# A change to a kernel

A Trainium2 kernel in raw Bass. Each change is traced through the code before it is run; then its result is given, and at the end why.

## The inputs

From the reference program:

~~~python
D_MODEL = 2048
BATCH = 1
SEQ = 512
DEPTH = 1
MIX_WIDTH = D_MODEL
ATTN_WIDTH = MIX_WIDTH // 2
POOL_WIDTH = MIX_WIDTH - ATTN_WIDTH
HEAD_DIM = 64
N_ATTN_HEADS = ATTN_WIDTH // (2 * HEAD_DIM)
ROT_DIM = HEAD_DIM // 4
ROPE_THETA = 500000.0
POOL_WINDOWS = (2, 4, 8, 16)
N_POOL_GROUPS = len(POOL_WINDOWS)
POOL_GROUP = POOL_WIDTH // N_POOL_GROUPS
IN_WIDTH = 4 * ATTN_WIDTH + 2 * POOL_WIDTH
Q_BLOCK = 128
EPS = 1e-6
kernel_name = 'hybrid_diffattn_pool_block'
_drawn_inputs = setup_inputs
def setup_inputs(seed: int = 0) -> dict:
    key = jax.random.key(seed)
    ks = jax.random.split(key, 14)
    nrm = jax.random.normal
    f32 = jnp.float32
    x = nrm(ks[0], (BATCH, SEQ, D_MODEL), f32)
    norm_w = 1.0 + 0.02 * nrm(ks[1], (DEPTH, D_MODEL), f32)
    w_in = nrm(ks[2], (DEPTH, D_MODEL, IN_WIDTH), f32) * D_MODEL ** -0.5
    q_norm_w = 1.0 + 0.02 * nrm(ks[3], (DEPTH, HEAD_DIM), f32)
    k_norm_w = 1.0 + 0.02 * nrm(ks[4], (DEPTH, HEAD_DIM), f32)
    lambda_q1 = 0.1 * nrm(ks[5], (DEPTH, HEAD_DIM), f32)
    lambda_k1 = 0.1 * nrm(ks[6], (DEPTH, HEAD_DIM), f32)
    lambda_q2 = 0.1 * nrm(ks[7], (DEPTH, HEAD_DIM), f32)
    lambda_k2 = 0.1 * nrm(ks[8], (DEPTH, HEAD_DIM), f32)
    subln_w = 1.0 + 0.02 * nrm(ks[9], (DEPTH, 2 * HEAD_DIM), f32)
    w_pool = nrm(ks[10], (DEPTH, N_POOL_GROUPS, POOL_GROUP, POOL_GROUP), f32) * POOL_GROUP ** -0.5
    pool_scale = 1.0 + 0.02 * nrm(ks[11], (DEPTH, POOL_WIDTH), f32)
    w_out = nrm(ks[12], (DEPTH, MIX_WIDTH, D_MODEL), f32) * MIX_WIDTH ** -0.5
    return {'x': x, 'norm_w': norm_w, 'w_in': w_in, 'q_norm_w': q_norm_w, 'k_norm_w': k_norm_w,
            'lambda_q1': lambda_q1, 'lambda_k1': lambda_k1, 'lambda_q2': lambda_q2, 'lambda_k2': lambda_k2,
            'subln_w': subln_w, 'w_pool': w_pool, 'pool_scale': pool_scale, 'w_out': w_out}
def setup_inputs(seed=0):
    import zlib
    import numpy as np
    out = dict(_drawn_inputs(seed))
    spreads = {}
    factors = {'norm_w': 3.41,
     'q_norm_w': 7.305,
     'k_norm_w': 8.0,
     'lambda_q1': 8.0,
     'lambda_q2': 3.2,
     'lambda_k2': 4.922,
     'subln_w': 8.0,
     'pool_scale': 8.0}
    for name, (base, spread) in spreads.items():
        noise = np.random.default_rng([zlib.crc32(name.encode()), seed]).standard_normal(out[name].shape)
        drawn = base * np.exp(spread * noise) if base else spread * noise
        out[name] = __import__('jax').numpy.asarray(drawn.astype(out[name].dtype))
    for name, factor in factors.items():
        out[name] = (out[name] * factor).astype(out[name].dtype)
    return out
~~~

## The kernel

This version passes the check below. Parts that the changes do not touch are left out, as marked.

~~~python
import math
from contextlib import ExitStack
import concourse.bass as bass
from concourse import mybir
F32 = mybir.dt.float32
F32R = mybir.dt.float32r
U8 = mybir.dt.uint8
ALU = mybir.AluOpType
ACT = mybir.ActivationFunctionType
AX_X = mybir.AxisListType.X
P = 128
HEAD_DIM = 64
N_WINDOWS = 4
EPS = 1e-6
LAMBDA_INIT = 0.2
PAD = 8
RAW_SLOTS = 4
W_SLOTS = 4
def hybrid_block(nc, x, norm_w, w_in, q_norm_w, k_norm_w, lq1, lk1, lq2, lk2, subln_w, w_pool,
                 pool_scale, w_out, identity, pair_ones, rope_cos, rope_sin, inv_count, out):
    SEQ, D = x.shape
    KT = D // P
    ST = SEQ // P
    A = w_in.shape[1] // 6
    GC = 256
    ROUNDS = A // GC
    UNITS, HALVES = 24, 48
    G_UNITS, G_HALVES = 4, 8
    IN_HALVES = ROUNDS * HALVES
    NC = 512
    KP = KT // 2
    SH = SEQ // 2
    HN = D // 2
    PASSES = 7
    P_HALVES = 2 * KP
    START = 1
    ITEMS = 2 * ST
    SCALE = 1.0 / math.sqrt(HEAD_DIM)
    XW = SEQ + 2 * PAD
    K, Q, V, GA, U, GP = range(6)
    COLUMNS = (A, 0, 2 * A, 3 * A, 4 * A, 5 * A)
    with ExitStack() as ctx:
        def sb(name, shape, dt=F32):
            return ctx.enter_context(nc.sbuf_tensor(name, shape, dt))
        def sem(name):
            return ctx.enter_context(nc.semaphore(name))
        ARENA = (2 * KT + KT) * SEQ * 4 + RAW_SLOTS * 4096 + 2 * W_SLOTS * 2048 + 3 * 8192 + 2 * 4096 + 2 * 8192 + 21120
        at0 = -(-nc.sbuf_base // 64) * 64
        sb("arena", [P, at0 - nc.sbuf_base + ARENA], U8)
        place = [at0]
        def fixed(name, shape, dt=F32, at=None):
            offset = place[0] if at is None else at
            size = 4
            for n in shape[1:]:
                size *= n
            if at is None:
                place[0] += size
            return nc.alloc_sbuf_tensor_at(name, shape, dt, offset=offset), offset
# ... lines 59 to 74 left out
        tall, _ = fixed("tall", [P, KP, HN], at=q_stack_at)
# ... lines 76 to 107 left out
        x_rstd = sb("x_rstd", [P, ST])
        row_max = sb("row_max", [P, 2])
        neg_max = sb("neg_max", [P, 2])
        row_sum = sb("row_sum", [P, 2])
        row_inv = sb("row_inv", [P, 2])
        coef = sb("coef", [P, 1])
        ps = ctx.enter_context(nc.psum_tensor("ps", [P, 8, 512], F32))
        S0, TB, OB = 4, 6, 7
        OUT_BANKS = ((0, 1, TB, OB), (2, 3, S0, S0 + 1))
        PASS_SET = (0, 1, 0, 1, 0, 1, 0)
        PASS_FRESH = (True, True, False, False, True, True, False)
        PASS_WIDE = (True, True, False, True, False, False, True)
        PASS_LANDED = (16, 16, 16, 32, 16, 48, 48)
        x_rows = mixed[:, :].rearrange("p (t n) -> p t n", t=ST)
        mixed_t = mixed[:, :].rearrange("p (k n) -> p k n", k=KT)
        def block_of(row, col, pair):
            return mixed_t[:, col * KP + 2 * pair:col * KP + 2 * pair + 2, row * SH:(row + 1) * SH]
        def sum_of(pair):
            return form_sum[:, 2 * pair:2 * pair + 2, :]
        def form_fp32(p, pair):
            return (block_of(0, 0, pair), sum_of(pair), block_of(0, 1, pair), sum_of(pair),
                    block_of(1, 0, pair), sum_of(pair), block_of(1, 1, pair))[p]
        def form_pair(split, p, pair):
            at = (p % 2) * (KP // 2) + pair
            return split[:, at, :].rearrange("p (j s) -> p j s", j=2)
        def form_tile(split, p, j, i):
            at = (p % 2) * (KP // 2) + j // 2
            return split[:, at, (j % 2) * SH + i * P:(j % 2) * SH + (i + 1) * P]
        def w_tile(p, j):
            if not PASS_WIDE[p]:
                return tall[:, j, :]
            return raw[:, j, :] if j < RAW_SLOTS else wide_b[:, j - RAW_SLOTS, :]
        def x_part(row, col, b):
            return (x_left, x_right)[col][:, row, b % 2, (b // 2) * NC:(b // 2 + 1) * NC]
        def corner_part(b):
            return corner[:, b % 2, (b // 2) * NC:(b // 2 + 1) * NC]
        norm_row = work[:, 0:D]
        norm_source = work[0:1, D:2 * D]
        def wk(i):
            return work[:, i * 2 * XW:(i + 1) * 2 * XW].rearrange("p (c n) -> p c n", c=2)[:, :, PAD:PAD + SEQ]
        def wk_cols(i, a, b):
            return work[:, i * 2 * XW:(i + 1) * 2 * XW].rearrange("p (c n) -> p c n", c=2)[:, :, a:b]
        def twice(t):
            return t[:, :].unsqueeze(1).to_broadcast([P, 2, SEQ])
# ... lines 152 to 162 left out
        w_hi_ready, w_lo_ready, w_used = sem("w_hi_ready"), sem("w_lo_ready"), sem("w_used")
# ... lines 164 to 172 left out
        head_done, head_normed, head_mixed = sem("head_done"), sem("head_normed"), sem("head_mixed")
        wp_hi_ready, wp_lo_ready = sem("wp_hi_ready"), sem("wp_lo_ready")
        diff_ready, diff_hi_ready, diff_lo_ready = sem("diff_ready"), sem("diff_hi_ready"), sem("diff_lo_ready")
        pool_done, pool_mixed = sem("pool_done"), sem("pool_mixed")
        form_summed, form_hi_ready, form_lo_ready = sem("form_summed"), sem("form_hi_ready"), sem("form_lo_ready")
        wide_in = [sem(f"wide_in{j}") for j in range(KP)]
        tall_in = [sem(f"tall_in{j}") for j in range(KP)]
        wide_added = [sem(f"wide_added{j}") for j in range(KP)]
        tall_added = [sem(f"tall_added{j}") for j in range(KP)]
        x_part_in = [sem(f"x_part_in{i}") for i in range(4)]
        bank_done, first_copied, bank_read = sem("bank_done"), sem("first_copied"), sem("bank_read")
        x_summed, out_stored = sem("x_summed"), sem("out_stored")
# ... lines 185 to 187 left out
        out_tiles = out.rearrange("(t p) n -> p t n", p=P)
        def w_block(row, col, j):
            return w_out_rows[:, row * KP + j, col * HN:(col + 1) * HN]
        def x_block(tensor, row, col):
            return tensor[:, 2 * row:2 * row + 2, col * HN:(col + 1) * HN]
        def p_halves(p, j, part):
            return IN_HALVES + P_HALVES * p + 2 * j + part + 1
        def wait_bank(engine, p, b):
            if b % 2 == 0:
                engine.wait_ge(bank_done, 2 * p + b // 2 + 1)
            else:
                engine.wait_ge(w_used, p_halves(p, KP - 1, b // 2))
        block = ctx.enter_context(nc.Block())
        @block.sync
        def _(sp):
            for t in range(ST):
                sp.dma_start(x_rows[:, t, :], x_tiles[:, t, :]).then_inc(x_in[t], 16)
            def load_in(unit, rnd):
                g, j = divmod(unit, G_UNITS)
                sp.dma_start(raw[:, unit % RAW_SLOTS, :].rearrange("p (k n) -> p k n", k=4),
                             w_in_rows[:, 4 * j:4 * j + 4, bass.ds(rnd * GC + COLUMNS[g], GC)]
                             ).then_inc(raw_in[unit % RAW_SLOTS], 16)
            def load_wide(j):
                sp.dma_start(w_tile(0, j), w_block(0, 0, j)).then_inc(wide_in[j], 16)
            def load_tall(j, row, col):
                sp.dma_start(tall[:, j, :], w_block(row, col, j)).then_inc(tall_in[j], 16)
            def load_x(row, col):
                sp.dma_start((x_left, x_right)[col][:, row], x_block(x_tiles, row, col)
                             ).then_inc(x_part_in[2 * row + col], 16)
            def store(row, col, p):
                sp.wait_ge(bank_read, 4 * p)
                sp.dma_start(x_block(out_tiles, row, col), (x_left, x_right)[col][:, row]).then_inc(out_stored, 16)
            for unit in range(RAW_SLOTS):
                load_in(unit, 0)
            for dst, src in ((ones_pair[:, :], pair_ones), (cos_t[:, :], rope_cos),
                             (sin_t[:, :], rope_sin), (sw[:, :], subln_w),
                             (qw[0:64, :], q_norm_w), (qw[64:128, :], q_norm_w),
                             (kw[0:64, :], k_norm_w), (kw[64:128, :], k_norm_w)):
                sp.dma_start(dst, src).then_inc(const_in, 16)
            for n, src in enumerate((lq1, lq2, lk1, lk2)):
                sp.dma_start(lam_in[:, n, :], src.to_broadcast([P, HEAD_DIM])).then_inc(lam_loaded, 16)
            def swap_halves(unit, rnd):
                if unit == 11:
                    sp.wait_ge(q_low_ready, rnd * 2 + 2)
                    sp.dma_start(q_stack[64:128, 0].bitcast(F32), q_low[0:64].bitcast(F32)).then_inc(q_moved, 16)
                    sp.dma_start(q_stack[0:64, 1].bitcast(F32), q_low[64:128].bitcast(F32)).then_inc(q_moved, 16)
                if unit == 10:
                    sp.wait_ge(qk_hi_ready, rnd * 4 + 2)
                    sp.dma_start(kh_twice[64:128, 0].bitcast(F32), kh_twice[0:64, 0].bitcast(F32)).then_inc(k_moved, 16)
                    sp.dma_start(kh_twice[0:64, 1].bitcast(F32), kh_twice[64:128, 1].bitcast(F32)).then_inc(k_moved, 16)
                    sp.wait_ge(k_low_ready, rnd * 2 + 2)
                    sp.dma_start(kl_twice[64:128, 0].bitcast(F32), kl_twice[0:64, 0].bitcast(F32)).then_inc(k_moved, 16)
                    sp.dma_start(kl_twice[0:64, 1].bitcast(F32), kl_twice[64:128, 1].bitcast(F32)).then_inc(k_moved, 16)
            with sp.Fori(0, ROUNDS - 1) as r:
                for unit in range(UNITS):
                    sp.wait_ge(w_lo_ready, r * HALVES + 2 * unit + 2)
                    nxt = unit + RAW_SLOTS
                    if nxt < UNITS:
                        load_in(nxt, r)
                    else:
                        load_in(nxt - UNITS, r + 1)
                    swap_halves(unit, r)
            r = ROUNDS - 1
            for unit in range(UNITS):
                sp.wait_ge(w_lo_ready, r * HALVES + 2 * unit + 2)
                nxt = unit + RAW_SLOTS
                if nxt < UNITS:
                    load_in(nxt, r)
                else:
                    load_wide(nxt - UNITS)
                swap_halves(unit, r)
            sp.wait_ge(head_done, ROUNDS * 2)
            for j in range(RAW_SLOTS, KP):
                load_wide(j)
            sp.wait_ge(pool_done, ROUNDS)
            sp.wait_ge(w_used, IN_HALVES)
            for p in range(PASSES):
                for j in range(KP):
                    if p == 0 or p == 1:
                        if j % 2 == 1:
                            sp.wait_ge(w_lo_ready, p_halves(p, j, 1))
                            load_tall(4 * p + j // 2, 1, 0)
                        if j == 2:
                            load_x(1 - p, 0)
                        if p == 1 and j == 6:
                            load_x(1, 1)
                    if p == 2:
                        sp.wait_ge(w_lo_ready, p_halves(p, j, 1))
                        load_tall(j, 0, 1)
                    if p == 3 and j == 0:
                        load_x(0, 1)
                    if p == 3 and j == 2:
                        store(0, 0, 2)
                    if p == 4:
                        sp.wait_ge(w_lo_ready, p_halves(p, j, 1))
                        load_tall(j, 1, 1)
                    if p == 5 and j == 2:
                        store(1, 1, 4)
                    if p == 6 and j == 2:
                        store(0, 1, 5)
            for b in range(4):
                sp.wait_ge(bank_read, 4 * (PASSES - 2) + b + 1)
                i, part = b % 2, b // 2
                sp.dma_start(out_tiles[:, 2 + i, part * NC:(part + 1) * NC], x_part(1, 0, b)).then_inc(out_stored, 16)
            sp.wait_ge(out_stored, 16 * 7)
        @block.gpsimd
        def _(pool):
            pool.wait_ge(norm_row_in, 16)
            nc.gpsimd.partition_broadcast(norm_row, norm_source, P).then_inc(norm_spread, 1)
            def add_wide(p, j, row, col):
                pool.wait_ge(w_lo_ready, p_halves(p, j, 1))
                pool.dma_start(w_tile(0, j), w_block(row, col, j), accum_op=ALU.add).then_inc(wide_added[j], 16)
            for j in range(KP):
                add_wide(0, j, 0, 1)
                if j == 0:
                    pool.wait_ge(pool_mixed, ROUNDS * 2 + START)
                    pool.wait_ge(head_mixed, ROUNDS * 2 + START)
                if j % 2 == 0:
                    pair = j // 2
                    nc.gpsimd.tensor_tensor(sum_of(pair), block_of(1, 0, pair), block_of(1, 1, pair), ALU.subtract
                                            ).then_inc(form_summed, 1)
            for j in range(KP):
                add_wide(1, j, 1, 1)
            for pair in range(KP // 2):
                pool.wait_ge(form_lo_ready, KP // 2 + pair + 1)
                nc.gpsimd.tensor_tensor(sum_of(pair), block_of(0, 0, pair), sum_of(pair), ALU.subtract
                                        ).then_inc(form_summed, 1)
            for pair in range(KP // 2):
                nc.gpsimd.tensor_tensor(block_of(1, 0, pair), block_of(0, 0, pair), block_of(1, 0, pair), ALU.subtract
                                        ).then_inc(form_summed, 1)
            for j in range(KP):
                pool.wait_ge(tall_in[j], 32)
                pool.dma_start(tall[:, j, :], w_block(1, 1, j), accum_op=ALU.add).then_inc(tall_added[j], 16)
            for pair in range(KP // 2):
                pool.wait_ge(form_lo_ready, 3 * (KP // 2) + pair + 1)
                nc.gpsimd.tensor_tensor(sum_of(pair), block_of(0, 1, pair), sum_of(pair), ALU.subtract
                                        ).then_inc(form_summed, 1)
            for j in range(KP):
                add_wide(3, j, 1, 0)
            for row, col in ((1, 1), (0, 1), (1, 0)):
                pool.wait_ge(x_part_in[2 * row + col], 16)
                if (row, col) == (1, 0):
                    pool.wait_ge(bank_read, 4)
                for b in range(4):
                    pool.wait_ge(bank_read, 8 + b + 1)
                    nc.gpsimd.tensor_tensor(x_part(row, col, b), x_part(row, col, b), corner_part(b),
                                            ALU.subtract if row > col else ALU.add).then_inc(x_summed, 1)
        @block.tensor
        def _(pe):
            for t in range(ST):
                pe.wait_ge(x_normed, t + 1)
                if t == 0:
                    pe.wait_ge(ident_in, 16)
                for b in range(2):
                    if t >= 2:
                        pe.wait_ge(h_lo_ready, 2 * (t - 2) + b + 1)
                    bank = 4 * (t % 2) + 2 * b
                    for i in range(8):
                        last = nc.tensor.transpose(ps[:, bank + i // 4, (i % 4) * P:(i % 4 + 1) * P],
                                                   x_rows[:, t, (8 * b + i) * P:(8 * b + i + 1) * P],
                                                   ident[:, :])
                    last.then_inc(x_transposed, 1)
            def products(dst, pairs, first, final):
                for i, (lhs, rhs) in enumerate(pairs):
                    last = nc.tensor.matmul(dst, lhs, rhs, start=first and i == 0,
                                            stop=final and i == len(pairs) - 1, skip_group_check=True)
                return last
            with pe.Fori(0, ROUNDS) as r:
                for m in range(HALVES):
# ... lines 357 to 372 left out
                    for kk in range(2):
                        k = 2 * hk + kk
                        for c in range(2):
                            wcol = slice(kk * GC + c * P, kk * GC + (c + 1) * P)
                            products(ps[:, bank + c, :],
                                     [(w_hi[:, slot, wcol], h_hi[:, k, :]), (w_hi[:, slot, wcol], h_lo[:, k, :])],
                                     k == 0, False)
                    pe.wait_ge(w_lo_ready, r * HALVES + m + 1)
                    for kk in range(2):
                        k = 2 * hk + kk
# ... lines 383 to 387 left out
                    if m in (9, 17):
                        n = int(m == 17)
                        pe.wait_ge(squares_low_ready, r * 4 + n + 1)
                        if n == 0:
                            pe.wait_ge(pool_mixed, r * 2 + START)
                        else:
                            pe.wait_ge(qk_normed, r * 2 + 1)
# ... lines 395 to 445 left out
                    if m in (41, 45):
# ... lines 447 to 450 left out
                        products(ps[:, TB if h else S0, :], [(ones_all_r[:, :], hsq_hi), (ones_all_r[:, :], hsq_lo)],
                                 True, True).then_inc(squares_summed, 1)
                    if m == 47:
                        pe.wait_ge(diff_lo_ready, r + 1 + START)
# ... lines 455 to 462 left out
                                                k == 0, k == 1)
                        last.then_inc(pool_done, 1)
            pe.wait_ge(evacuated, ROUNDS * 4 - 1 + START)
            pe.wait_ge(rstd_ready, ROUNDS * 4 + START)
            pe.wait_ge(head_normed, ROUNDS * 2 + START)
            for h in range(PASSES * P_HALVES):
                p, hj = divmod(h, P_HALVES)
                j, part = divmod(hj, 2)
                slot = h % W_SLOTS
                if hj == 0 and p == 1:
                    pe.wait_ge(evacuated, ROUNDS * 4 + START)
                    pe.wait_ge(pool_mixed, ROUNDS * 2 + START)
                if j % 2 == 0 and part == 0:
                    pe.wait_ge(form_lo_ready, (KP // 2) * p + j // 2 + 1)
                pe.wait_ge(w_lo_ready, IN_HALVES + h + 1)
                for i in range(2):
                    b = 2 * part + i
                    bank = OUT_BANKS[PASS_SET[p]][b]
                    if j == 0 and p == 2:
                        pe.wait_ge(first_copied, b + 1)
                    if j == 0 and p >= 3:
                        pe.wait_ge(bank_read, 4 * (p - 3) + b + 1)
                    hi, lo = form_tile(h_hi, p, j, i), form_tile(h_lo, p, j, i)
                    last = products(ps[:, bank, :],
                                    [(hi, w_hi[:, slot, :]), (lo, w_hi[:, slot, :]), (hi, w_lo[:, slot, :])],
                                    j == 0 and PASS_FRESH[p], j == KP - 1)
                    if j == KP - 1 and i == 0:
                        last.then_inc(bank_done, 1)
                last.then_inc(w_used, 1)
        @block.scalar
        def _(act):
# ... lines 494 to 499 left out
            def x_high(t, b):
                act.wait_ge(x_transposed, 2 * t + b + 1)
                bank = 4 * (t % 2) + 2 * b
                nc.scalar.copy(h_hi[:, 8 * b:8 * b + 8, t * P:(t + 1) * P],
                               ps[:, bank:bank + 2, :].rearrange("p b (k s) -> p (b k) s", s=P)
                               ).then_inc(h_hi_ready, 1)
            def x_stats(t):
                act.wait_ge(x_in[t], 16)
                nc.scalar.activation(at_hi[:, :, :].rearrange("p t n -> p (t n)"), x_rows[:, t, :], ACT.Square,
                                     accum_out=x_ss[:, t:t + 1]).then_inc(x_squared, 1)
                act.wait_ge(x_squared, t + 1)
                nc.scalar.activation(x_rms[:, t:t + 1], x_ss[:, t:t + 1], ACT.Sqrt, bias=eps_t[:, :],
                                     scale=1.0 / D).then_inc(x_rms_ready, 1)
            def split_high(h, rnd, base=0, rounds=HALVES):
                unit, part = divmod(h, 2)
                if part == 0:
                    act.wait_ge(raw_in[unit % RAW_SLOTS],
                                (rnd * (rounds // 2 // RAW_SLOTS) + (base // 2 + unit) // RAW_SLOTS + 1) * 16)
                if h >= W_SLOTS or base:
                    act.wait_ge(w_used, rnd * rounds + base + h - W_SLOTS + 1)
                nc.scalar.copy(w_hi[:, h % W_SLOTS, :], raw[:, unit % RAW_SLOTS, part * 512:part * 512 + 512]
                               ).then_inc(w_hi_ready, 1)
# ... lines 522 to 535 left out
            def rstd(dst, src, width, count):
                act.wait_ge(squares_summed, count)
                nc.scalar.activation(dst, src, ACT.Ln, bias=eps_t[:, :], scale=1.0 / width).then_inc(log_ready, 1)
                act.wait_ge(log_ready, count)
                nc.scalar.activation(dst, dst, ACT.Exp, scale=-0.5).then_inc(rstd_ready, 1)
            def squares(full, high, src):
                nc.scalar.activation(full, src, ACT.Square).then_inc(squares_ready, 1)
                nc.scalar.activation(high, src, ACT.Square).then_inc(squares_ready, 1)
            def form_high(p, pair):
                if p == 0:
                    act.wait_ge(w_used, IN_HALVES - G_HALVES + 2)
                    act.wait_ge(head_mixed, 2 * pair + 2 + START)
                elif p == 1:
                    act.wait_ge(w_used, IN_HALVES - G_HALVES + 4)
                else:
                    act.wait_ge(w_used, p_halves(p - 2, KP - 1, 1))
                if p == 2 or p == 6:
                    act.wait_ge(pool_mixed, ROUNDS * 2 + START)
                elif p > 0:
                    act.wait_ge(form_summed, (KP // 2) * (0, 0, 0, 1, 2, 3)[p] + pair + 1)
                nc.scalar.copy(form_pair(h_hi, p, pair), form_fp32(p, pair)).then_inc(form_hi_ready, 1)
            def split_form_w(h):
                p, hj = divmod(h, P_HALVES)
                j, part = divmod(hj, 2)
                if part == 0:
                    act.wait_ge((wide_in, wide_added, tall_in, wide_added, tall_added, tall_in, wide_added)[p][j],
                                PASS_LANDED[p])
                act.wait_ge(w_used, IN_HALVES + h - W_SLOTS + 1)
                nc.scalar.copy(w_hi[:, h % W_SLOTS, :], w_tile(p, j)[:, part * 512:part * 512 + 512]
                               ).then_inc(w_hi_ready, 1)
            def act_round(r, last_round=False):
                for m in range(1, HALVES + 1):
                    if m in (8, 16):
                        n = m // 8 - 1
                        if n == 0:
                            nc.scalar.preload_act_table_set(LN_EXP)
                        act.wait_ge(w_used, r * HALVES + m)
                        if n == 0:
                            act.wait_ge(pool_mixed, r * 2 + START)
                        squares(wk(3 * n), sq_hi, ps[:, 2 * n:2 * n + 2, :])
                    if m in (10, 18):
# ... lines 577 to 591 left out
                    if m == 4:
                        act.wait_ge(wp_lo_ready, r + START)
                        act.wait_ge(pool_mixed, r * 2 + START)
                        act.dma_start(wp_raw[:, :].rearrange("p (k n) -> p k n", k=2),
                                      w_pool[:, bass.ds(r * 2, 2), :]).then_inc(wp_in, 16)
# ... lines 597 to 608 left out
                    if m == 33:
                        nc.scalar.preload_act_table(ACT.Silu)
                        act.wait_ge(w_used, r * HALVES + 32)
                        act.wait_ge(head_mixed, r * 2 + START)
                        nc.scalar.activation(gate[:, :, :], ps[:, 2:4, :], ACT.Silu).then_inc(evacuated, 1)
                        nc.scalar.preload_act_table_set(LN_EXP)
# ... lines 615 to 630 left out
                    if m in (39, 44):
                        h = int(m == 44)
                        act.wait_ge(head_done, r * 2 + h + 1)
                        act.wait_ge(head_mixed, r * 2 + h + START)
                        act.wait_ge(scored, r * ITEMS + ITEMS)
                        squares(head_out[:, :], hsq_hi, ps[:, OB, :])
# ... lines 637 to 652 left out
                        nc.scalar.activation(wk(0), ps[:, 2:4, :], ACT.Silu).then_inc(evacuated, 1)
                    if last_round and 44 <= m < 47:
                        form_high(0, m - 44)
            with act.Fori(0, ROUNDS - 1) as r:
                act_round(r)
            act_round(ROUNDS - 1, last_round=True)
            form_high(0, KP // 2 - 1)
            for h in range(W_SLOTS, PASSES * P_HALVES):
                p, hj = divmod(h, P_HALVES)
                split_form_w(h)
                if hj in (4, 7, 10, 13) and p + 1 < PASSES:
                    form_high(p + 1, (hj - 4) // 3)
                if p == 1 and hj in (2, 3):
                    for b in (2 * hj - 4, 2 * hj - 3):
                        wait_bank(act, 0, b)
                        nc.scalar.copy(corner_part(b), ps[:, OUT_BANKS[0][b], :]).then_inc(first_copied, 1)
        @block.vector
        def _(dve):
            steps = [0]
            def setup(ins):
                steps[0] += 1
                ins.then_inc(setup_step, 1)
                dve.wait_ge(setup_step, steps[0])
            setup(nc.vector.memset(eps_t[:, :], EPS))
            for started in (head_normed, head_mixed, pool_mixed, wp_lo_ready, diff_lo_ready):
                dve.sem_inc(started, START)
            def x_low(t, b):
                dve.wait_ge(h_hi_ready, 2 * t + b + 1)
                bank = 4 * (t % 2) + 2 * b
                nc.vector.tensor_tensor(h_lo[:, 8 * b:8 * b + 8, t * P:(t + 1) * P],
                                        ps[:, bank:bank + 2, :].rearrange("p b (k s) -> p (b k) s", s=P),
                                        h_hi[:, 8 * b:8 * b + 8, t * P:(t + 1) * P].bitcast(F32), ALU.subtract
                                        ).then_inc(h_lo_ready, 1)
            dve.wait_ge(norm_spread, 1)
            def x_norm(t):
                dve.wait_ge(x_rms_ready, t + 1)
                setup(nc.vector.reciprocal(x_rstd[:, t:t + 1], x_rms[:, t:t + 1]))
                nc.vector.scalar_tensor_tensor(out=x_rows[:, t, :], in0=x_rows[:, t, :], scalar=x_rstd[:, t:t + 1],
                                               in1=norm_row, op0=ALU.mult, op1=ALU.mult).then_inc(x_normed, 1)
            def split_low(h, rnd, base=0, rounds=HALVES):
                unit, part = divmod(h, 2)
                dve.wait_ge(w_hi_ready, rnd * rounds + base + h + 1)
                nc.vector.tensor_tensor(w_lo[:, h % W_SLOTS, :],
                                        raw[:, unit % RAW_SLOTS, part * 512:part * 512 + 512],
                                        w_hi[:, h % W_SLOTS, :].bitcast(F32), ALU.subtract).then_inc(w_lo_ready, 1)
            x_norm(0)
            x_norm(1)
# ... lines 700 to 720 left out
            setup(nc.vector.tensor_scalar(neg_lam[:, :], neg_lam[:, :], LAMBDA_INIT, None, ALU.subtract))
            def form_low(p, pair):
                dve.wait_ge(form_hi_ready, (KP // 2) * p + pair + 1)
                nc.vector.tensor_tensor(form_pair(h_lo, p, pair), form_fp32(p, pair),
                                        form_pair(h_hi, p, pair).bitcast(F32), ALU.subtract
                                        ).then_inc(form_lo_ready, 1)
            def split_form_low(h):
                p, hj = divmod(h, P_HALVES)
                j, part = divmod(hj, 2)
                dve.wait_ge(w_hi_ready, IN_HALVES + h + 1)
                nc.vector.tensor_tensor(w_lo[:, h % W_SLOTS, :], w_tile(p, j)[:, part * 512:part * 512 + 512],
                                        w_hi[:, h % W_SLOTS, :].bitcast(F32), ALU.subtract).then_inc(w_lo_ready, 1)
            def dve_round(r, last_round=False):
                step = [0]
                def chain(ins):
                    step[0] += 1
                    ins.then_inc(dve_step, 1)
                    dve.wait_ge(dve_step, r * STEPS + step[0])
                for m in range(1, HALVES + 1):
# ... lines 740 to 766 left out
                    if m in (16, 20):
                        nc.vector.tensor_tensor(wk(0), wk(2), wk(1), ALU.add).then_inc(qk_rotated, 1)
                    if m in (18, 22):
                        n = int(m == 22)
# ... lines 771 to 777 left out
                    if 1 <= i <= ITEMS and not odd:
# ... lines 779 to 783 left out
                        nc.vector.scalar_tensor_tensor(out=probs[:, 0, :], in0=probs[:, 1, :],
                                                       scalar=coef[:, :], in1=probs[:, 0, :],
                                                       op0=ALU.mult, op1=ALU.add).then_inc(attn_ready, 1)
                    if last_round and m + 3 >= HALVES:
                        split_form_low(m + 3 - HALVES)
# ... lines 789 to 807 left out
                    if m == 26:
                        for h in range(2):
                            dve.wait_ge(v_hi_ready, r * 2 + h + 1)
                            nc.vector.tensor_tensor(v_lo[:, h, :], ps[:, TB + h, :], v_hi[:, h, :].bitcast(F32),
                                                    ALU.subtract).then_inc(v_lo_ready, 1)
                    if m == 42:
                        dve.wait_ge(wp_hi_ready, r + 1)
                        nc.vector.tensor_tensor(wp_lo, wp_raw[:, :], wp_hi.bitcast(F32),
                                                ALU.subtract).then_inc(wp_lo_ready, 1)
                    if m == 41:
                        dve.wait_ge(evacuated, r * 4 + 3 + START)
                        chain(nc.vector.tensor_tensor(wk_cols(1, 1, 527), wk_cols(0, 0, 526), wk_cols(0, 1, 527),
                                                      ALU.add))
                    if m in (43, 47):
# ... lines 822 to 827 left out
                        nc.vector.tensor_tensor(mixed[:, bass.ds(r * (2 * SEQ) + h * SEQ, SEQ)], head_out[:, :],
                                                gate[:, h, :], ALU.mult).then_inc(head_mixed, 1)
                    if m == 43:
                        chain(nc.vector.tensor_tensor(wk_cols(2, 2, 526), wk_cols(1, 1, 525), wk_cols(1, 3, 527),
# ... lines 832 to 836 left out
                    if m == 45:
# ... lines 838 to 840 left out
                        chain(nc.vector.tensor_tensor(wk(4), chosen, twice(inv_cnt), ALU.mult))
                        nc.vector.tensor_tensor(wk(4), wk(4), wk(0), ALU.subtract).then_inc(diff_ready, 1)
                    if m == 46:
                        dve.wait_ge(diff_hi_ready, r + 1)
                        nc.vector.tensor_tensor(diff_lo, wk(4), diff_hi.bitcast(F32), ALU.subtract
                                                ).then_inc(diff_lo_ready, 1)
                    if m == 48:
# ... lines 848 to 850 left out
                        for c in range(2):
                            nc.vector.scalar_tensor_tensor(
                                out=mixed[:, bass.ds(r * (2 * SEQ) + (8 + c) * SEQ, SEQ)], in0=ps[:, S0 + c, :],
                                scalar=p_scale[:, c:c + 1], in1=wk(0)[:, c, :], op0=ALU.mult, op1=ALU.mult
                            ).then_inc(pool_mixed, 1)
                    if last_round and 44 <= m < 47:
                        form_low(0, m - 44)
                assert step[0] == STEPS, step[0]
            with dve.Fori(0, ROUNDS - 1) as r:
                dve_round(r)
            dve_round(ROUNDS - 1, last_round=True)
            def read_bank(p, b):
                wait_bank(dve, p, b)
                bank = ps[:, OUT_BANKS[PASS_SET[p]][b], :]
                if p == 1 and b == 0:
                    dve.wait_ge(x_part_in[2], 16)
                if p == 2 and b == 0:
                    dve.wait_ge(x_part_in[0], 16)
                if p == 3:
                    dve.wait_ge(first_copied, b + 1)
                if p >= 4:
                    dve.wait_ge(x_summed, 4 * (p - 4) + b + 1)
                row, col = (None, (1, 0), (0, 0), None, (1, 1), (0, 1), (1, 0))[p] or (0, 0)
                to = corner_part(b) if p == 3 else x_part(row, col, b)
                if p == 3:
                    ins = nc.vector.tensor_tensor(to, bank, to, ALU.subtract)
                elif p == 4:
                    ins = nc.vector.tensor_tensor(to, to, bank, ALU.subtract)
                else:
                    ins = nc.vector.tensor_tensor(to, bank, to, ALU.add)
                ins.then_inc(bank_read, 1)
            form_low(0, KP // 2 - 1)
            for h in range(W_SLOTS, PASSES * P_HALVES):
                p, hj = divmod(h, P_HALVES)
                split_form_low(h)
                if hj in (4, 7, 10, 13) and p + 1 < PASSES:
                    form_low(p + 1, (hj - 4) // 3)
                if p >= 2 and hj in (2, 3):
                    for b in (2 * hj - 4, 2 * hj - 3):
                        read_bank(p - 1, b)
            for b in range(4):
                read_bank(PASSES - 1, b)
CONSTS = 8
LN_EXP = "natural_log_exp_and_others"
STEPS = 36
ROPE_PARTNER = list(range(8, 16)) + list(range(0, 8)) + list(range(16, 32))
def kernel(x, norm_w, w_in, q_norm_w, k_norm_w, lambda_q1, lambda_k1, lambda_q2, lambda_k2, subln_w,
           w_pool, pool_scale, w_out):
    import numpy as np
    import concourse.bacc as bacc
# ... lines 901 to 906 left out
    inv_freq = (500000.0 ** (-np.arange(0, 2 * half, 2, dtype=np.float64) / (2 * half))).astype(f)
    ang = np.arange(seq, dtype=f)[None, :] * inv_freq[:, None]
    cos, sin = np.cos(ang.astype(np.float64)).astype(f), np.sin(ang.astype(np.float64)).astype(f)
    rope_cos, rope_sin = np.ones((P, seq), f), np.zeros((P, seq), f)
# ... lines 911 to 929 left out
    args = [nc.dram_tensor(f"in_{n}", a.shape, mybir.dt.from_np(a.dtype), kind="ExternalInput").ap()
            for n, a in arrays.items()]
    out = nc.dram_tensor("out", (seq, d), F32, kind="ExternalOutput").ap()
# ... lines 933 to 936 left out
~~~

## The check

Each version is built for the chip and then run in the instruction-level simulator with its race detector on. The run must end, and the outputs must be finite and agree with the reference within bounds. A version can fail by a data race, a semaphore race, a deadlock, NaN or inf, wrong values, a read of memory that it has not written, or a refusal by the build. The simulator fills memory that was never written with NaN and refuses most reads of bytes that still belong to an earlier tile. The race detector takes semaphore waits and drains, with what follows from them, as order. Queue order serves between TensorE's matmuls and transposes, except in the row-tile case below; on another engine it does not order a compute instruction's write after an earlier compute instruction's read, whatever the distance. It also counts as data races, when nothing orders them, two engines on one PSUM bank and 32-partition quadrant, reads included; two matmuls from different row tiles of one tiling mode into one bank and quadrant; and two Pool instructions in which different Q7 cores both read or both write the same 16 partitions, the cores being counted from each operand's start partition. A wait on an engine's compute instruction covers its earlier compute instructions. Most reads of SBUF or PSUM bytes last written under another tensor's name are refused, padding included.

## Change 1, to the kernel above

~~~diff
--- before.py
+++ after.py
@@ -114,10 +114,10 @@
         ps = ctx.enter_context(nc.psum_tensor("ps", [P, 8, 512], F32))
         S0, TB, OB = 4, 6, 7
         OUT_BANKS = ((0, 1, TB, OB), (2, 3, S0, S0 + 1))
-        PASS_SET = (0, 1, 0, 1, 0, 1, 0)
-        PASS_FRESH = (True, True, False, False, True, True, False)
-        PASS_WIDE = (True, True, False, True, False, False, True)
-        PASS_LANDED = (16, 16, 16, 32, 16, 48, 48)
+        PASS_SET = (0, 0, 1, 0, 1, 0, 1)
+        PASS_FRESH = (True, False, True, True, False, True, True)
+        PASS_WIDE = (True, False, True, False, True, False, True)
+        PASS_LANDED = (16, 16, 16, 32, 32, 16, 48)
         x_rows = mixed[:, :].rearrange("p (t n) -> p t n", t=ST)
         mixed_t = mixed[:, :].rearrange("p (k n) -> p k n", k=KT)
         def block_of(row, col, pair):
@@ -125,8 +125,8 @@
         def sum_of(pair):
             return form_sum[:, 2 * pair:2 * pair + 2, :]
         def form_fp32(p, pair):
-            return (block_of(0, 0, pair), sum_of(pair), block_of(0, 1, pair), sum_of(pair),
-                    block_of(1, 0, pair), sum_of(pair), block_of(1, 1, pair))[p]
+            return (block_of(0, 0, pair), block_of(0, 1, pair), sum_of(pair), block_of(0, 1, pair),
+                    sum_of(pair), block_of(1, 0, pair), block_of(1, 1, pair))[p]
         def form_pair(split, p, pair):
             at = (p % 2) * (KP // 2) + pair
             return split[:, at, :].rearrange("p (j s) -> p j s", j=2)
@@ -214,8 +214,7 @@
             def load_x(row, col):
                 sp.dma_start((x_left, x_right)[col][:, row], x_block(x_tiles, row, col)
                              ).then_inc(x_part_in[2 * row + col], 16)
-            def store(row, col, p):
-                sp.wait_ge(bank_read, 4 * p)
+            def store(row, col):
                 sp.dma_start(x_block(out_tiles, row, col), (x_left, x_right)[col][:, row]).then_inc(out_stored, 16)
             for unit in range(RAW_SLOTS):
                 load_in(unit, 0)
@@ -261,30 +260,27 @@
                 load_wide(j)
             sp.wait_ge(pool_done, ROUNDS)
             sp.wait_ge(w_used, IN_HALVES)
-            for p in range(PASSES):
+            for j in range(KP):
+                load_tall(j, 1, 0)
+            load_x(0, 0)
+            for p in range(1, PASSES):
                 for j in range(KP):
-                    if p == 0 or p == 1:
-                        if j % 2 == 1:
-                            sp.wait_ge(w_lo_ready, p_halves(p, j, 1))
-                            load_tall(4 * p + j // 2, 1, 0)
-                        if j == 2:
-                            load_x(1 - p, 0)
-                        if p == 1 and j == 6:
-                            load_x(1, 1)
-                    if p == 2:
+                    if p == 1:
                         sp.wait_ge(w_lo_ready, p_halves(p, j, 1))
-                        load_tall(j, 0, 1)
-                    if p == 3 and j == 0:
+                        load_tall(j, 1, 1)
+                    if p == 2 and j == 0:
+                        load_x(1, 0)
                         load_x(0, 1)
                     if p == 3 and j == 2:
-                        store(0, 0, 2)
-                    if p == 4:
-                        sp.wait_ge(w_lo_ready, p_halves(p, j, 1))
-                        load_tall(j, 1, 1)
-                    if p == 5 and j == 2:
-                        store(1, 1, 4)
-                    if p == 6 and j == 2:
-                        store(0, 1, 5)
+                        load_x(1, 1)
+                        sp.wait_ge(bank_read, 4)
+                        store(0, 0)
+                    if p == 6 and j == 0:
+                        sp.wait_ge(x_summed, 4)
+                        store(0, 1)
+                    if p == 6 and j == 4:
+                        sp.wait_ge(x_summed, 12)
+                        store(1, 1)
             for b in range(4):
                 sp.wait_ge(bank_read, 4 * (PASSES - 2) + b + 1)
                 i, part = b % 2, b // 2
@@ -299,39 +295,13 @@
                 pool.dma_start(w_tile(0, j), w_block(row, col, j), accum_op=ALU.add).then_inc(wide_added[j], 16)
             for j in range(KP):
                 add_wide(0, j, 0, 1)
-                if j == 0:
-                    pool.wait_ge(pool_mixed, ROUNDS * 2 + START)
-                    pool.wait_ge(head_mixed, ROUNDS * 2 + START)
-                if j % 2 == 0:
-                    pair = j // 2
-                    nc.gpsimd.tensor_tensor(sum_of(pair), block_of(1, 0, pair), block_of(1, 1, pair), ALU.subtract
-                                            ).then_inc(form_summed, 1)
             for j in range(KP):
-                add_wide(1, j, 1, 1)
-            for pair in range(KP // 2):
-                pool.wait_ge(form_lo_ready, KP // 2 + pair + 1)
-                nc.gpsimd.tensor_tensor(sum_of(pair), block_of(0, 0, pair), sum_of(pair), ALU.subtract
-                                        ).then_inc(form_summed, 1)
-            for pair in range(KP // 2):
-                nc.gpsimd.tensor_tensor(block_of(1, 0, pair), block_of(0, 0, pair), block_of(1, 0, pair), ALU.subtract
-                                        ).then_inc(form_summed, 1)
+                add_wide(2, j, 1, 1)
             for j in range(KP):
-                pool.wait_ge(tall_in[j], 32)
-                pool.dma_start(tall[:, j, :], w_block(1, 1, j), accum_op=ALU.add).then_inc(tall_added[j], 16)
-            for pair in range(KP // 2):
-                pool.wait_ge(form_lo_ready, 3 * (KP // 2) + pair + 1)
-                nc.gpsimd.tensor_tensor(sum_of(pair), block_of(0, 1, pair), sum_of(pair), ALU.subtract
-                                        ).then_inc(form_summed, 1)
+                pool.wait_ge(w_lo_ready, p_halves(3, j, 1))
+                pool.dma_start(tall[:, j, :], w_block(0, 1, j), accum_op=ALU.add).then_inc(tall_added[j], 16)
             for j in range(KP):
-                add_wide(3, j, 1, 0)
-            for row, col in ((1, 1), (0, 1), (1, 0)):
-                pool.wait_ge(x_part_in[2 * row + col], 16)
-                if (row, col) == (1, 0):
-                    pool.wait_ge(bank_read, 4)
-                for b in range(4):
-                    pool.wait_ge(bank_read, 8 + b + 1)
-                    nc.gpsimd.tensor_tensor(x_part(row, col, b), x_part(row, col, b), corner_part(b),
-                                            ALU.subtract if row > col else ALU.add).then_inc(x_summed, 1)
+                add_wide(4, j, 1, 0)
         @block.tensor
         def _(pe):
             for t in range(ST):
@@ -469,7 +439,7 @@
                 p, hj = divmod(h, P_HALVES)
                 j, part = divmod(hj, 2)
                 slot = h % W_SLOTS
-                if hj == 0 and p == 1:
+                if hj == 0 and p == 2:
                     pe.wait_ge(evacuated, ROUNDS * 4 + START)
                     pe.wait_ge(pool_mixed, ROUNDS * 2 + START)
                 if j % 2 == 0 and part == 0:
@@ -478,7 +448,7 @@
                 for i in range(2):
                     b = 2 * part + i
                     bank = OUT_BANKS[PASS_SET[p]][b]
-                    if j == 0 and p == 2:
+                    if j == 0 and p == 1:
                         pe.wait_ge(first_copied, b + 1)
                     if j == 0 and p >= 3:
                         pe.wait_ge(bank_read, 4 * (p - 3) + b + 1)
@@ -549,16 +519,20 @@
                     act.wait_ge(w_used, IN_HALVES - G_HALVES + 4)
                 else:
                     act.wait_ge(w_used, p_halves(p - 2, KP - 1, 1))
-                if p == 2 or p == 6:
+                if p == 1 or p == 6:
                     act.wait_ge(pool_mixed, ROUNDS * 2 + START)
-                elif p > 0:
-                    act.wait_ge(form_summed, (KP // 2) * (0, 0, 0, 1, 2, 3)[p] + pair + 1)
+                elif p == 2:
+                    act.wait_ge(form_summed, pair + 1)
+                elif p == 3 or p == 4:
+                    act.wait_ge(form_summed, KP // 2 + 2 * pair + 2)
+                elif p == 5:
+                    act.wait_ge(form_summed, 3 * (KP // 2) + pair + 1)
                 nc.scalar.copy(form_pair(h_hi, p, pair), form_fp32(p, pair)).then_inc(form_hi_ready, 1)
             def split_form_w(h):
                 p, hj = divmod(h, P_HALVES)
                 j, part = divmod(hj, 2)
                 if part == 0:
-                    act.wait_ge((wide_in, wide_added, tall_in, wide_added, tall_added, tall_in, wide_added)[p][j],
+                    act.wait_ge((wide_in, tall_in, wide_added, tall_in, wide_added, tall_added, wide_added)[p][j],
                                 PASS_LANDED[p])
                 act.wait_ge(w_used, IN_HALVES + h - W_SLOTS + 1)
                 nc.scalar.copy(w_hi[:, h % W_SLOTS, :], w_tile(p, j)[:, part * 512:part * 512 + 512]
@@ -659,13 +633,13 @@
             form_high(0, KP // 2 - 1)
             for h in range(W_SLOTS, PASSES * P_HALVES):
                 p, hj = divmod(h, P_HALVES)
-                split_form_w(h)
-                if hj in (4, 7, 10, 13) and p + 1 < PASSES:
-                    form_high(p + 1, (hj - 4) // 3)
                 if p == 1 and hj in (2, 3):
                     for b in (2 * hj - 4, 2 * hj - 3):
                         wait_bank(act, 0, b)
                         nc.scalar.copy(corner_part(b), ps[:, OUT_BANKS[0][b], :]).then_inc(first_copied, 1)
+                split_form_w(h)
+                if hj in (4, 7, 10, 13) and p + 1 < PASSES:
+                    form_high(p + 1, (hj - 4) // 3)
         @block.vector
         def _(dve):
             steps = [0]
@@ -859,35 +833,77 @@
             with dve.Fori(0, ROUNDS - 1) as r:
                 dve_round(r)
             dve_round(ROUNDS - 1, last_round=True)
+            def form_sum_of(to, left, right):
+                nc.vector.tensor_tensor(to, left, right, ALU.subtract).then_inc(form_summed, 1)
             def read_bank(p, b):
                 wait_bank(dve, p, b)
                 bank = ps[:, OUT_BANKS[PASS_SET[p]][b], :]
-                if p == 1 and b == 0:
+                if p == 1:
+                    dve.wait_ge(x_part_in[0], 16)
+                    to = x_part(0, 0, b)
+                    ins = nc.vector.tensor_tensor(to, bank, to, ALU.add)
+                elif p == 2:
                     dve.wait_ge(x_part_in[2], 16)
-                if p == 2 and b == 0:
-                    dve.wait_ge(x_part_in[0], 16)
-                if p == 3:
+                    to = x_part(1, 0, b)
+                    ins = nc.vector.tensor_tensor(to, bank, to, ALU.add)
+                elif p == 3:
+                    dve.wait_ge(x_part_in[1], 16)
+                    to = x_part(0, 1, b)
+                    ins = nc.vector.tensor_tensor(to, bank, to, ALU.add)
+                elif p == 4:
                     dve.wait_ge(first_copied, b + 1)
-                if p >= 4:
-                    dve.wait_ge(x_summed, 4 * (p - 4) + b + 1)
-                row, col = (None, (1, 0), (0, 0), None, (1, 1), (0, 1), (1, 0))[p] or (0, 0)
-                to = corner_part(b) if p == 3 else x_part(row, col, b)
-                if p == 3:
-                    ins = nc.vector.tensor_tensor(to, bank, to, ALU.subtract)
-                elif p == 4:
-                    ins = nc.vector.tensor_tensor(to, to, bank, ALU.subtract)
+                    ins = nc.vector.tensor_tensor(corner_part(b), bank, corner_part(b), ALU.subtract)
+                elif p == 5:
+                    dve.wait_ge(x_summed, 4 + b + 1)
+                    to = x_part(1, 1, b)
+                    nc.vector.tensor_tensor(to, to, bank, ALU.subtract).then_inc(x_summed, 1)
+                    to = x_part(1, 0, b)
+                    ins = nc.vector.tensor_tensor(to, bank, to, ALU.add)
                 else:
+                    dve.wait_ge(x_summed, 12 + b + 1)
+                    to = x_part(1, 0, b)
                     ins = nc.vector.tensor_tensor(to, bank, to, ALU.add)
                 ins.then_inc(bank_read, 1)
+            def add_corner(row, col, b, op):
+                to = x_part(row, col, b)
+                nc.vector.tensor_tensor(to, to, corner_part(b), op).then_inc(x_summed, 1)
             form_low(0, KP // 2 - 1)
             for h in range(W_SLOTS, PASSES * P_HALVES):
                 p, hj = divmod(h, P_HALVES)
                 split_form_low(h)
                 if hj in (4, 7, 10, 13) and p + 1 < PASSES:
-                    form_low(p + 1, (hj - 4) // 3)
-                if p >= 2 and hj in (2, 3):
+                    pair = (hj - 4) // 3
+                    form_low(p + 1, pair)
+                    if p == 1:
+                        dve.wait_ge(form_lo_ready, 2 * (KP // 2) + pair + 1)
+                        form_sum_of(sum_of(pair), block_of(0, 0, pair), sum_of(pair))
+                        dve.wait_ge(form_summed, KP // 2 + 2 * pair + 1)
+                        form_sum_of(block_of(0, 1, pair), block_of(0, 1, pair), sum_of(pair))
+                if p == 0 and hj in (6, 9, 12, 15):
+                    pair = (hj - 6) // 3
+                    if pair == 0:
+                        dve.wait_ge(head_mixed, ROUNDS * 2 + START)
+                        dve.wait_ge(pool_mixed, ROUNDS * 2 + START)
+                    form_sum_of(sum_of(pair), block_of(1, 0, pair), block_of(1, 1, pair))
+                if p == 3 and hj in (6, 9, 12, 15):
+                    pair = (hj - 6) // 3
+                    form_sum_of(block_of(1, 0, pair), block_of(0, 0, pair), block_of(1, 0, pair))
+                if 2 <= p < 6 and hj in (2, 3):
                     for b in (2 * hj - 4, 2 * hj - 3):
                         read_bank(p - 1, b)
+                if p == 5 and hj in (5, 6, 8, 9):
+                    b = (5, 6, 8, 9).index(hj)
+                    dve.wait_ge(bank_read, 12 + b + 1)
+                    if b == 0:
+                        dve.wait_ge(x_part_in[3], 16)
+                    add_corner(0, 1, b, ALU.add)
+                if p == 5 and hj in (11, 12, 14, 15):
+                    add_corner(1, 1, (11, 12, 14, 15).index(hj), ALU.add)
+                if p == 6 and hj in (2, 3, 4, 5):
+                    read_bank(5, hj - 2)
+                if p == 6 and hj in (7, 8, 9, 10):
+                    dve.wait_ge(bank_read, 16 + hj - 7 + 1)
+                    add_corner(1, 0, hj - 7, ALU.subtract)
             for b in range(4):
                 read_bank(PASSES - 1, b)
 CONSTS = 8
~~~

### Trace

1. The diff in its order.
 - `PASS_SET`, `PASS_FRESH`, `PASS_WIDE`, `PASS_LANDED` and `form_fp32`: the seven passes are reordered, which alters banks, weight buffers and landing counts.
 - `store` loses its wait. SP now issues all eight `load_tall(j, 1, 0)` at once, and the x loads and stores move.
 - GpSimd: every `tensor_tensor` goes, and the accumulating DMAs into wide and tall stay.
 - PE: the evacuation waits move to p == 2 and the `first_copied` wait to p == 1.
 - ACT: new `form_summed` thresholds, new weight semaphores, and the corner copy now precedes the split.
 - DVE: takes over the form sums and corner sums, with new `read_bank` waits.

2. Algebra. Write M for `block_of` and W for `w_block`.
 - p0: M00·W00, set 0.
 - p1: M01·W10, set 0, continuing. This gives C00.
 - p2: (M10−M11)(W00+W01), set 1, fresh.
 - p3: `block_of(0,1)` is now M01−S2 with S2 = M00−M10+M11, times W11, set 0, fresh.
 - p4: S2·(W00+W01+W11), set 1, continuing p2.
 - p5: (M00−M10)(W11+W01), set 0, fresh.
 - p6: M11·(W00+W01+W11+W10), set 1, fresh.

 Corner = p2+p4−M00W00 = M00W01 + S2·W11. Then C01 = corner+p3 and C11 = corner−p5. C10 = p2+p5+p6−corner. `read_bank` and `add_corner` use these signs, so the products are right.

3. Weights. Does each pass find its weights landed? p1 waits `tall_in` 16. SP reloads W11 after `p_halves(1, j, 1)`, and p3 waits 32. GpSimd adds W01 after `p_halves(3, j, 1)`, and p5 waits `tall_added` 16. Wide: 16 at p2, 32 at p4, 48 at p6, fed by `add_wide(0)`, `add_wide(2)`, `add_wide(4)`. Each accumulate follows a split that had waited for the previous full count. That meets the Trainium skill's "DMA: Bandwidth & Descriptors", which requires a semaphore wait between an accumulate and another access of the same bytes. The GpSimd waits rise in pass order, so none blocks an earlier one.

4. Does PE reuse a bank too early? `bank_read` is 1..4 for p1, 5..8 for p2, 9..12 for p3, 13..16 for p4, 17..20 for p5 and 21..24 for p6. PE at p waits `4 * (p - 3) + b + 1`: p3 waits for p1's read (set 0), p4 for p2's (set 1), p5 for p3's, p6 for p4's. p2 is the first user of banks 2, 3, 4, 5, and its evacuation waits moved with it. p1 continues set 0 only after `first_copied`, b by b. The PSUM page says a matmul without `first_mm` adds where the bit is set. Banks 0, 1, 6, 7 keep p0's bits and banks 2..5 keep p2's until p4, so the continuation holds.

5. Can the p1 start deadlock? PE hj 0 needs `first_copied` 1 and 2, which ACT gives at hj 2 before split hj 2. ACT needs `bank_done` 1 and `w_used` for p0 hj 14, both from p0. At hj 3 it copies b 2 and 3, needing p0 hj 15. Splits for p1 hj 0 and 1 are already issued and need only p0 hj 12 and 13 and `tall_in[0]` at 16. No cycle.

6. Form sums, pair 0. DVE at p0 hj 6 waits `head_mixed` and `pool_mixed`, then writes `sum_of(0)`, count 1; hj 9, 12, 15 give 2..4. ACT at p1 hj 4 waits 1 for form 2. `form_low(2, 0)` follows with `form_lo_ready` 9, and DVE waits for 9 before overwriting `sum_of(0)`. It then waits `form_summed` 5 and writes `block_of(0,1,0)`, count 6. Form 3 at p2 and form 4 at p3 wait 4+0+2 = 6. For pair 3 the counts are 11 and 12, and ACT waits 12.

7. Is a same-engine write after read left open? `block_of(0,1,0)` was read by DVE in `form_low(1, 0)`; the wait for `form_lo_ready` 9 covers it. ACT's reads for form 1 are covered through `form_hi_ready`. At p3, `block_of(1,0)` is overwritten after DVE read it at p0, and p1's wait for `form_summed` 5 onward covers counts 1..4. The p3 writes give 13..16, and form 5 waits 12+pair+1. `block_of(0,0)` and `block_of(1,1)` are never overwritten, so forms 0 and 6 read good data.

8. Form buffers. `form_high(p)` for p >= 2 waits until pass p−2 has ended on PE, the same alternation of four slots as before. Form 1 needs the pool half of `mixed`, and waits `pool_mixed`. That wait also places DVE's m == 47 and 48 work before ACT's corner copies, replacing the order once inherited through GpSimd.

9. x and corner.
 - `read_bank(1)` waits `x_part_in[0]`, `read_bank(2)` waits [2], `read_bank(3)` waits [1]. All are issued earlier by SP without a dependency on those reads.
 - `read_bank(4)` waits `first_copied`, then rewrites the corner, counts 13..16.
 - p5 hj 5, 6, 8, 9 wait 13..16 and give `x_summed` 1..4; `x_part_in[3]` is waited at b == 0. hj 11..15 give 5..8.
 - p6 hj 2..5 wait 5..8, subtract p5 from x(1,1) (9..12), then add p5 into x(1,0) (17..20).
 - hj 7..10 wait 17..20 and give 13..16. `read_bank(6)` waits 13..16.

 Each read after write on DVE has a semaphore between. Every DVE add takes one PSUM input at most.

10. Stores. (0,0) follows `bank_read` 4, (0,1) follows `x_summed` 4, and (1,1) follows `x_summed` 12, when all its subtractions are done. The last four follow `bank_read` 21..24. Three stores and four parts make 7·16, the final wait.

11. Early loads. Does `load_tall(0..7, 1, 0)` overwrite something live? Formerly the first also waited `w_lo_ready` IN+4, issued by DVE at m == 48 after the last `head_mixed` product at m == 47. Now SP has only `head_done`, `pool_done` and `w_used` IN_HALVES. `pool_done` follows `diff_lo_ready`, at m == 46, so DVE's last read of `gate`, `head_out` and the norm factors at m == 47 is not ordered before the load. Whether any lies in `tall` stands in left-out lines. The arena sum is suggestive: `tall` is 8·4096 = 32768 bytes at `q_stack_at`, equal to `3 * 8192 + 2 * 4096`. That would fit `q_stack`, `kh_twice`, `kl_twice` and two V buffers, all consumed by `head_done`, with any PE views closed by `pool_done`. This stays a residual risk, not a finding.

12. Does the earlier `load_x(0, 0)`, or x(0,1) at p2, hit live bytes? Forms use indices 0..7 of `h_hi` and `h_lo`. Their upper halves are 16384 bytes each, the size of `x_left` and `x_right`, and are free once `w_used` reaches IN_HALVES. Placement is left out, so this too rests on size alone.

13. Weighing. No printed line gives a race, a cycle or a wrong sum. The riskiest printed access is the in-place `block_of(0, 1, pair)` write, closed by `dve.wait_ge(form_lo_ready, 2 * (KP // 2) + pair + 1)`. The main doubt is step 11's overlay, which would be a data race. The forecast is a pass.

Verdict before the run: it passes the check (chance of passing: 80 in 100).

### Result

The version passed the check. It also gave the right result on a Trainium2 chip.

## Why change 1 passed

A near version deadlocked:

~~~text
DeadlockException: Deadlock detected!
simulate(): machine quiescent with 6 timeline(s) still parked — deadlock:
  The program has branches, so an instruction said to be still to come may never run.
  Core 0: DVE is stuck at I-4746 (TensorTensor, kernel.py:865): x_summed (Sem205) is 16 and must be >= 17. Everything found on this core that adds to it has run; DVE I-4733 (TensorTensor, kernel.py:869) is the last in program order.
  Core 0: ACT is stuck at I-4762 (EventSemaphore, just after kernel.py:538): barrier_Pool_Activation_PE_DVE_SP_release (Sem97) is 0 and must be >= 1. PL I-4771 (EventSemaphore) would add 4, but comes 1 instruction after I-4770, where PL is stuck.
[cut]
~~~

From that version to this one:

~~~diff
--- before.py
+++ after.py
@@ -280,5 +280,5 @@
                         store(0, 1)
                     if p == 6 and j == 4:
-                        sp.wait_ge(x_summed, 16)
+                        sp.wait_ge(x_summed, 12)
                         store(1, 1)
             for b in range(4):
@@ -861,5 +861,5 @@
                     ins = nc.vector.tensor_tensor(to, bank, to, ALU.add)
                 else:
-                    dve.wait_ge(x_summed, 16 + b + 1)
+                    dve.wait_ge(x_summed, 12 + b + 1)
                     to = x_part(1, 0, b)
                     ins = nc.vector.tensor_tensor(to, bank, to, ALU.add)
~~~

The place that could most easily have broken is the final count of `x_summed`.

DVE now makes every increment:
- `add_corner(0, 1, ...)` takes it to 1..4 and `add_corner(1, 1, ...)` to 5..8.
- The subtraction in `read_bank(5, b)` takes it to 9..12.
- `add_corner(1, 0, ...)` takes it to 13..16.

Nothing else adds to it, so 16 is its ceiling. `read_bank(6, b)` waits `dve.wait_ge(x_summed, 12 + b + 1)`, that is 13..16. Each value is the increment that finished the same `x_part(1, 0, b)`, so the wait is both reachable and the needed order before the last add.

The near version waited `16 + b + 1`. Its message says `x_summed` "is 16 and must be >= 17", with everything that adds to it already run. That is `read_bank(6, 0)` asking for a seventeenth increment.

The other differing line, `sp.wait_ge(x_summed, 16)`, is reachable. By the code it would only delay `store(1, 1)`; this alone is not run. With 12, the store follows the last subtraction into `x_part(1, 1, b)`.

The rule comes from the code and the message: a `wait_ge` above the total of all increments never passes. ACT, parked at the end barrier, is a consequence.

The trace in hindsight. Step 9 decided it: it counted `x_summed` through 4, 8, 12 and 16 and matched `read_bank(6)` to 13..16. Step 10 did the same for the store of (1,1) at 12. Recounted, both hold.



Step 13 named the in-place `block_of(0, 1, pair)` write as riskiest; that is sound, though the near failure lay in step 9's counts.

Steps 11 and 12 rested on left-out placement lines and on sizes. The checker's pass settles that no race was found between the early `load_tall(j, 1, 0)` or the x loads and earlier data. The right result on the chip agrees, but does not prove that order.

To carry over. When a change moves a semaphore's increments to another engine and renumbers its waits, total every increment to the end and check that the last wait, here `read_bank(6, 3)`, asks for no more than that total and for the increment that finished its own operand.
